# A change to a kernel

A Trainium2 kernel in Tile. Each change is traced through the code before it is run; then its result is given, and at the end why.

## The inputs

From the reference program:

~~~python
D_MODEL = 1024
BATCH = 1
SEQ = 256
DEPTH = 2
GRID_W = 64
CTX_LEN = 256
CHUNK = 128
Q_BLOCK = 128
ROPE_BASE = 10000.0
EPS = 1e-6
BRANCH_DIM = D_MODEL // 2
N_BRANCH = 4
CONV_DIM = BRANCH_DIM
CONV_WIDTH = 31
SSM_INNER = BRANCH_DIM
SSM_HEAD_DIM = 64
SSM_HEADS = SSM_INNER // SSM_HEAD_DIM
SSM_GROUPS = 2
SSM_STATE = 128
SSM_CONV = 5
SSM_XBC = SSM_INNER + 2 * SSM_GROUPS * SSM_STATE
RET_HEADS = 4
RET_QK_DIM = 64
RET_INNER = BRANCH_DIM
RET_V_DIM = RET_INNER // RET_HEADS
MLA_HEADS = 8
MLA_NOPE = 64
MLA_ROPE = 32
MLA_V = BRANCH_DIM // MLA_HEADS
MLA_Q_RANK = 384
MLA_KV_RANK = 256
MLA_INNER = MLA_HEADS * MLA_V
FFN_DIM = ((8 * D_MODEL // 3 + 255) // 256) * 256
IN_SPLITS = (
    2 * CONV_DIM,
    SSM_INNER, SSM_XBC, 2 * SSM_HEADS,
    RET_HEADS * RET_QK_DIM, RET_HEADS * RET_QK_DIM, RET_INNER, RET_INNER,
    MLA_Q_RANK, MLA_KV_RANK, MLA_ROPE,
    N_BRANCH * D_MODEL,
)
N_IN = sum(IN_SPLITS)
kernel_name = 'hybrid_gated_parallel_dit_block'
~~~

The reference program's inputs, by name, type and shape:

~~~text
x: float32 [1, 256, 1024]
c: float32 [1, 1024]
ctx: float32 [1, 256, 1024]
c_ctx: float32 [1024]
w_ada: float32 [2, 1024, 6144]
b_ada: float32 [2, 6144]
norm1_g: float32 [2, 1024]
norm2_g: float32 [2, 1024]
w_in: float32 [2, 1024, 8880]
conv_w: float32 [2, 31, 512]
conv_b: float32 [2, 512]
conv_ln_g: float32 [2, 512]
conv_ln_b: float32 [2, 512]
ssm_conv_w: float32 [2, 5, 1024]
ssm_conv_b: float32 [2, 1024]
ssm_dt_bias: float32 [2, 2, 8]
ssm_a_log: float32 [2, 2, 8]
ssm_d: float32 [2, 8]
ssm_norm_g: float32 [2, 512]
ret_decay: float32 [2, 2, 4]
ret_gn_g: float32 [2, 512]
ret_gn_b: float32 [2, 512]
mla_q_norm_g: float32 [2, 384]
mla_kv_norm_g: float32 [2, 256]
mla_w_uq: float32 [2, 384, 768]
mla_w_ukv: float32 [2, 256, 1024]
w_branch: float32 [2, 4, 512, 1024]
w_out: float32 [2, 1024, 1024]
w_ffn_in: float32 [2, 1024, 5632]
w_ffn_out: float32 [2, 2816, 1024]
final_norm_g: float32 [1024]
~~~

## The kernel

This version passes the check below. Parts that the changes do not touch are left out, as marked.

~~~python
import itertools
from collections import deque
from contextlib import ExitStack
import numpy as np
import concourse.bass as bass
import concourse.tile as tile
from concourse import mybir
from concourse._compat import with_exitstack
F32 = mybir.dt.float32
F32R = mybir.dt.float32r
I32 = mybir.dt.int32
AF = mybir.ActivationFunctionType
ALU = mybir.AluOpType
AX = mybir.AxisListType
D = 1024
KD = D // 128
SEQ = 256
T = 512
L = 2
GRID_W = 64
EPS = 1e-6
CW = 31
FFN = 2816
KF = FFN // 128
ALL = slice(None)
NSLOT = 70
NRAW, NBUF = 6, 3
NLOAD, AHEAD = 3, 2
NMM = 4
FP = ("m", "sr")
MIX = ("smr c", "smr c")
LOOK = (7e3, 3e3)
PACE = (1.4, 1.5)
GATES = (2, 16)
SIZES = (1024, 512, 1024, 16, 256, 256, 512, 512, 384, 256, 32, 4096)
OFF = {}
# ... lines 37 to 40 left out
PCOL = {}
# ... lines 42 to 47 left out
NPAR = _o
CCOL = {}
# ... lines 50 to 54 left out
NCON = _o
def ffn_groups(l):
    return [(0, 11), (11, 22)] if l == 0 else [(0, 22)]
def n_blocks():
    return L * (70 * KD + 18 + 16 + 128 + 64 + 3 * KD * KF + 32) + (L - 1) * (64 + 11 * KD)
NCHUNK = (n_blocks() + 7) // 8
def ar(o, n=128):
    return np.arange(o, o + n)
def heads(first, n, stride, off, size):
    return np.concatenate([stride * h + off + np.arange(size) for h in range(first, first + n)])
class Wide(tuple):
    pass
class Slots:
    def __init__(self, pool, n):
        self.pool, self.free, self.of, self.k = pool, deque(range(n)), {}, 0
        self.half, self.users = {}, {}
    def _slot(self, shape, dtype):
        i = self.free.popleft()
        self.k += 1
        return i, self.pool.tile(shape, dtype, tag=f"s{i}", name=f"u{self.k}", bufs=1)
# ... lines 75 to 91 left out
    def pair(self, n):
        return self([128, n], F32R), self([128, n], F32R)
    def wide(self, n):
        t = self([128, 2 * n], F32R)
        w = Wide((t[:, 0:n], t[:, n:2 * n]))
        w.both = t
        return w
    def put(self, *ts):
        for t in ts:
            t = t.both if isinstance(t, Wide) else t
            if isinstance(t, (tuple, list)):
                self.put(*t)
                continue
            i = self.of.pop(id(t))[0]
            self.users[i] -= 1
            if self.users[i] == 0:
                for d, (j, _) in list(self.half.items()):
                    if j == i:
                        del self.half[d]
                self.free.append(i)
@with_exitstack
def trunk(ctx: ExitStack, tc: tile.TileContext, xin: bass.AP, cin: bass.AP, par: bass.AP, con: bass.AP,
          w_ada: bass.AP, wst: bass.AP, out: bass.AP, wlist: list):
    nc = tc.nc
    V, G = nc.vector, nc.gpsimd
# ... lines 117 to 119 left out
        def activation(o, *a, **k):
            clk["act"] += 130 + 0.85 * width(o)
            nc.scalar.activation(o, *a, **k)
        @staticmethod
        def copy(o, i):
            clk["act"] += 130 + 0.85 * width(o)
            nc.scalar.copy(o, i)
    who = {"now": 0, "last": None}
    class PE:
        @staticmethod
        def _place(i):
            if who["now"]:
                if who["last"] is not None:
                    tc.add_manual_dep(i.ins, who["last"].ins.name,
                                      mybir.DependencyInfo(mybir.DependencyClass.NoSync, mybir.DependencyReason.DATA),
                                      reason="no sooner than its place in the program")
            else:
                who["last"] = i
        @staticmethod
        def matmul(*a, **k):
            PE._place(nc.tensor.matmul(*a, **k))
        @staticmethod
        def transpose(*a, **k):
            PE._place(nc.tensor.transpose(*a, **k))
    PS = bass.MemoryType.PSUM
    cpool = ctx.enter_context(tc.tile_pool(name="const", bufs=1))
    ppool = ctx.enter_context(tc.tile_pool(name="par", bufs=2))
    wpool = ctx.enter_context(tc.tile_pool(name="w", bufs=NBUF))
    upool = ctx.enter_context(tc.tile_pool(name="u", bufs=1))
    small = ctx.enter_context(tc.tile_pool(name="small", bufs=4))
    psm = ctx.enter_context(tc.tile_pool(name="psm", bufs=NMM, space=PS))
    psx = ctx.enter_context(tc.tile_pool(name="psx", bufs=8 - NMM, space=PS))
    U = Slots(upool, NSLOT)
    dpool = ctx.enter_context(tc.tile_pool(name="dram", bufs=1, space=bass.MemoryType.DRAM))
    spill = dpool.tile([128, KD, SEQ], F32, name="spill")
    cnt = [0]
    def nm(s):
        cnt[0] += 1
        return f"{s}_{cnt[0]}"
    def mm():
        return psm.tile([128, 512], F32, tag="mm", name=nm("mm"))
    def mx():
        return psx.tile([128, 512], F32, tag="mx", name=nm("mx"))
    def sm(shape, tag, dtype=F32, bufs=2):
        return small.tile(shape, dtype, tag=tag, name=nm(tag), bufs=bufs)
    def width(o):
        n_ = 1
        for d_ in o.shape[1:]:
            n_ *= d_
        return n_
    def stt(o, i0, s, i1, op0, op1):
        clk["dve"] += 65 + 1.17 * width(o)
        V.scalar_tensor_tensor(out=o, in0=i0, scalar=s, in1=i1, op0=op0, op1=op1)
    def tt(o, i0, i1, op):
        clk["dve"] += 65 + 1.1 * width(o)
        V.tensor_tensor(out=o, in0=i0, in1=i1, op=op)
    def red(o, i, op):
        clk["dve"] += 65 + 1.15 * width(i)
        V.tensor_reduce(out=o, in_=i, axis=AX.X, op=op)
    def ts(o, i0, s1, op0, s2=None, op1=None):
        clk["dve"] += 65 + 0.8 * width(o)
        if op1 is None:
            V.tensor_scalar(out=o, in0=i0, scalar1=s1, scalar2=None, op0=op0)
        else:
            V.tensor_scalar(out=o, in0=i0, scalar1=s1, scalar2=s2, op0=op0, op1=op1)
    MUL, ADD, SUB, MAX = ALU.mult, ALU.add, ALU.subtract, ALU.max
    def split(hi, lo, src, scale=None):
        if scale is None:
            A.copy(hi, src)
            tt(lo, src, hi.bitcast(F32), SUB)
        else:
            A.activation(hi, src, AF.Copy, scale=scale)
            stt(lo, src, scale, hi.bitcast(F32), MUL, SUB)
    def mm3(o, ah, al, bh, bl, start, stop):
        clk["pe"] += 1.26 * width(o)
        PE.matmul(o, ah, bh, start=start, stop=False, skip_group_check=True)
        PE.matmul(o, ah, bl, start=False, stop=False, skip_group_check=True)
        PE.matmul(o, al, bh, start=False, stop=stop, skip_group_check=True)
    clk = {"pe": 0.0, "dve": 0.0, "act": 0.0}
    def mmx(o, a, b, start, stop):
        if len(a) == 2:
            mm3(o, a[0], a[1], b[0], b[1], start, stop)
        else:
            clk["pe"] += 1.68 * width(o)
            PE.matmul(o, a[0], b[0], start=start, stop=stop, skip_group_check=True)
    def mmp(o, c, a, b, start, stop):
        clk["pe"] += 2 * 0.94 * width(b[0])
        for e in range(2):
            r = slice(64 * e, 64 * e + 64)
            PE.matmul(o[r, c], a[:, r], b[e], start=start, stop=stop, tile_position=(0, 64 * e), skip_group_check=True)
    def cut(op, *idx):
        return tuple(t[idx] for t in op)
# ... lines 212 to 233 left out
    c_raw = cpool.tile([128, KD, 2], F32, name="c_raw")
    A.dma_start(c_raw, cin)
    nres = CCOL["delta"][0]
    cons = cpool.tile([128, nres], F32, name="cons")
    A.dma_start(cons[:, 0:128], con[:, 0:128])
    def C(n):
        o, s = CCOL[n]
        return cons[:, o:o + s]
    params = []
    for l in range(L):
        t = cpool.tile([128, NPAR], F32, name=f"par{l}")
# ... lines 245 to 247 left out
    one = cpool.tile([128, 1], F32, name="one")
    G.memset(one, 1.0)
    cs = cpool.tile([128, KD, 32], F32, name="cs")
    G.memset(cs, 0.0)
    pick = cpool.tile([128, 2, 32], F32, name="pick")
# ... lines 253 to 255 left out
    ct = cpool.tile([128, KD, 2], F32, name="ct")
    A.activation(ct, c_raw, AF.Tanh, scale=0.5)
    stt(ct, ct, 1.0, c_raw, ADD, MUL)
    ts(cs[:, :, 0:2], ct, 0.5, MUL)
    W = {"ahead": AHEAD, "pos": 0, "dma": 0, "split": 0, "raw": {}, "hl": {}}
    def w_load(chunk):
        while W["dma"] <= min(chunk, NCHUNK - 1):
            t = wpool.tile([128, 1024], F32, tag="raw", name=nm("raw"), bufs=NRAW)
            nc.sync.dma_start(t, wst[W["dma"]])
            W["raw"][W["dma"]] = t
            W["dma"] += 1
    def w_ensure(chunk):
        while W["split"] <= min(chunk + W["ahead"], NCHUNK - 1):
            c = W["split"]
            w_load(c + NLOAD)
            hi = wpool.tile([128, 1024], F32R, tag="whi", name=nm("whi"))
            lo = wpool.tile([128, 1024], F32R, tag="wlo", name=nm("wlo"))
            with tc.high_priority():
                raw_ = W["raw"].pop(c)
                A.copy(hi, raw_)
                for o_ in (0, 512):
                    tt(lo[:, o_:o_ + 512], raw_[:, o_:o_ + 512], hi[:, o_:o_ + 512].bitcast(F32), SUB)
            W["hl"][c] = (hi, lo)
            W["hl"].pop(c - 8, None)
            W["split"] += 1
    def w_take(blocks, align=1):
        W["pos"] = (W["pos"] + align - 1) // align * align
        pos = W["pos"]
        wlist.append((pos, blocks))
        W["pos"] += len(blocks)
        return pos
    def w_block(b, n=1):
        w_ensure(b // 8)
        hi, lo = W["hl"][b // 8]
        o = (b % 8) * 128
        return hi[:, o:o + 128 * n], lo[:, o:o + 128 * n]
    def linear(arr, nk, cols, X, N, k0=0, c0=0):
        pos = w_take([(arr, k0 + k, cols) for k in range(nk)])
        ps = mm()
        c = slice(c0, c0 + N)
        for k in range(nk):
            wh, wl = w_block(pos + k)
            mm3(ps[:, c], wh, wl, X[k][0][:, c], X[k][1][:, c], k == 0, k == nk - 1)
        return ps
    def linear_wide(arr, nk, cols, X, k0=0):
        pos = w_take([(arr, k0 + k, cols) for k in range(nk)])
        ps = mm()
        clk["pe"] += 1.26 * SEQ * nk
        for k in range(nk):
            wh, wl = w_block(pos + k)
            PE.matmul(ps, wh, X[k].both, start=k == 0, stop=False, skip_group_check=True)
            PE.matmul(ps[:, 0:SEQ], wl, X[k][0], start=False, stop=k == nk - 1, skip_group_check=True)
        return ps[:, 0:SEQ], ps[:, SEQ:2 * SEQ]
    def linears_by_stream(specs, X, n):
# ... lines 310 to 313 left out
        for s in range(n):
            c = slice(s * SEQ, (s + 1) * SEQ)
            for i, ps in enumerate(pss):
                for k in range(KD):
                    wh, wl = w_block(pos[i] + k)
# ... lines 319 to 323 left out
    mods = [ppool.tile([128, 48, 2], F32, tag="mod", name=f"mod{l}") for l in range(L)]
    def ada_finish(l, c0, w, ps):
        sb, n = U([128, w]), w // 128
        A.copy(sb, ps[:, 0:w])
        p2 = mx()
        for b in range(n):
            PE.transpose(p2[:, b * 128:(b + 1) * 128], sb[:, b * 128:(b + 1) * 128], ident)
        U.put(sb)
        o, t0 = PCOL["bada"][0], c0 // 128
        bd = params[l][:, o + t0:o + t0 + 4 * n]
        tt(mods[l][:, t0:t0 + 4 * n, :].rearrange("p (j b) s -> p j b s", j=4),
           p2[:, 0:w].rearrange("p (b j m) -> p j b m", b=n, j=4)[:, :, :, 0:2],
           bd.rearrange("p (j b) -> p j b", j=4).unsqueeze(3).to_broadcast([128, 4, n, 2]), ADD)
    def ada_load(l, c0, w):
        tl = []
        for k in range(KD):
            for o in range(c0, c0 + 4 * w, 512):
                t = U([128, 512])
                nc.sync.dma_start(t, w_ada[l, k * 128:(k + 1) * 128, o:o + 512])
                tl.append(t)
        return tl
    def ada_now(l, c0, w, tl):
        ps, n = mx(), w // 128
        for k in range(KD):
            for j in range(4):
                o = j * w % 512
                PE.matmul(ps[32 * j:32 * j + 32, 0:w], cs[:, k, :], tl[k * n + j * w // 512][:, o:o + w], start=k == 0,
                          stop=k == KD - 1, tile_position=(0, 32 * j), skip_group_check=True)
            U.put(tl[k * n:(k + 1) * n])
        ada_finish(l, c0, w, ps)
    def ada_steps(l, c0, streams):
        w, acc, some = 256, {}, 2 // len(streams)
        for k0 in range(0, KD, some):
            tl = []
            for k in range(k0, k0 + some):
                t = wpool.tile([128, 1024], F32, tag="raw", name=nm("raw"), bufs=NRAW)
                nc.sync.dma_start(t, w_ada[l, k * 128:(k + 1) * 128, c0:c0 + 1024])
                tl.append((k, t))
            yield
            for (k, t), s, h in itertools.product(tl, streams, range(2)):
                th, c = t[:, 512 * h:512 * h + 512], cs[:, k, s:s + 1]
                if k == 0:
                    acc[s, h] = U([128, 512])
                    ts(acc[s, h], th, c, MUL)
                else:
                    stt(acc[s, h], th, c, acc[s, h], MUL, ADD)
        yield
        ps = mx()
        who["now"] += 2
        for i, s in enumerate(streams):
            for j in range(4):
                PE.matmul(ps[32 * j:32 * j + 32, 0:w], pick[:, s, :], acc[s, j // 2][:, j % 2 * w:j % 2 * w + w],
                          start=i == 0, stop=i == len(streams) - 1, tile_position=(0, 32 * j), skip_group_check=True)
        who["now"] -= 2
        for t in acc.values():
            U.put(t)
        ada_finish(l, c0, w, ps)
        yield
    def rsqrt(v, shape):
        y, s, ti = sm(shape, "rs_y"), sm(shape, "rs_s"), sm(shape, "rs_i", I32)
        with tc.high_priority():
            ts(ti, v.bitcast(I32), 1, ALU.logical_shift_right)
            ts(y.bitcast(I32), ti, -1, MUL, 0x5F3759DF, ADD)
            tt(s, y, y, MUL)
            tt(s, s, v, MUL)
# ... lines 389 to 394 left out
    def tok_sums(sums, N):
        nb = N // 128
        p = mx()
        for i, tiles in enumerate(sums):
            for b in range(nb):
                for j, t in enumerate(tiles):
                    PE.matmul(p[:, i * nb + b:i * nb + b + 1], t[:, b * 128:(b + 1) * 128], one, start=j == 0,
                              stop=j == len(tiles) - 1, skip_group_check=True)
        return p[:, 0:len(sums) * nb].rearrange("p (i b) -> p i b", b=nb)
    def rstd_of(sums, N, n, merge=True):
        shape = [128, len(sums), N // 128]
        if merge:
            r = sm(shape, "toks")
            for i, tiles in enumerate(sums):
                if len(tiles) == 2:
                    t = tiles.pop()
# ... lines 411 to 415 left out
                red(r[:, i, :], p[:, :N].rearrange("p (b t) -> p b t", t=128), ADD)
            ts(r, r, 1.0 / n, MUL, EPS, ADD)
            return rsqrt(r, shape)
        r = sm(shape, "toks")
        ts(r, tok_sums(sums, N), 1.0 / n, MUL, EPS, ADD)
        return rsqrt(r, shape)
    def bcast(r, N):
        p = mx()
        for b in range(N // 128):
            PE.transpose(p[:, b * 128:(b + 1) * 128], r[:, b:b + 1].to_broadcast([128, 128]), ident)
        return p
    def sq_add(acc, src, N):
        t = U([128, N])
        A.activation(t[:, :N], src, AF.Square)
        acc = acc or []
        if len(acc) < 2:
            return acc + [t]
        tt(acc[0][:, :N], acc[0][:, :N], acc[1][:, :N], ADD)
        U.put(acc[1])
        return [acc[0], t]
    def stats(acc):
        rs = rstd_of([acc], SEQ, D, False)
        U.put(acc)
        return bcast(rs[:, 0, :], SEQ)
    def modulation(l, gname, ct0):
        o, _ = PCOL[gname]
        a = sm([128, KD, 2], "moda")
        stt(a, mods[l][:, ct0 + 8:ct0 + 16, :], 1.0, params[l][:, o:o + 8].unsqueeze(2).to_broadcast([128, 8, 2]), ADD, MUL)
        return a, mods[l][:, ct0:ct0 + 8, :]
    def norm_apply(hx, src, s, rb, ab):
        c = slice(s * SEQ, (s + 1) * SEQ)
        for k in range(KD):
            y = U([128, SEQ])
            hi, lo = hx[k]
            b = ab[1][:, k, s:s + 1]
            stt(y, src[k][:, c], ab[0][:, k, s:s + 1], rb[:, 0:SEQ], MUL, MUL)
            A.activation(hi[:, c], y, AF.Identity, bias=b)
            stt(lo[:, c], y, b, hi[:, c].bitcast(F32), ADD, SUB)
            U.put(y)
    fill = deque()
    def filler(n=1):
        for _ in range(n):
            while fill:
                try:
                    next(fill[0])
                    break
                except StopIteration:
                    fill.popleft()
    def interleave(lin, others, lookahead):
        gens, done = [lin, *others], set()
# ... lines 466 to 489 left out
    for k in range(KD):
        for s in range(2):
            accs[s] = sq_add(accs[s], xs[k][:, s * SEQ:(s + 1) * SEQ], SEQ)
    rbs = [stats(a_) for a_ in accs]
    tl = ada_load(0, 0, 512)
    w_load(1)
    nc.sync.dma_start(cons[:, 128:], con[:, 128:nres])
    ada_now(0, 0, 512, tl)
    for c0 in range(2048, 6144, 1024):
        fill.append(ada_steps(0, c0, (0, 1)))
    ab = modulation(0, "n1g", 0)
    hx = [U.pair(T) for _ in range(KD)]
# ... lines 502 to 504 left out
    for l in range(L):
        last = l == L - 1
        ns = 1 if last else 2
        N = SEQ * ns
        nb = N // 128
# ... lines 510 to 512 left out
        def P(n, i=0, w=1):
            o, _ = PCOL[n]
            return prm[:, o + i:o + i + w]
        if not last:
            for c0 in range(0, 5120, 1024):
                fill.append(ada_steps(l + 1, c0, (0, 1) if c0 < 2048 else (0,)))
        convw = ppool.tile([128, 4 * CW], F32, tag="convw", name=nm("convw"))
        ts(convw, P("convw", 0, 4 * CW), 0.5, MUL)
        dpar = ppool.tile([128, 24], F32, tag="dpar", name=nm("dpar"))
        ts(dpar[:, 0:4], P("ssmd", 0, 4), 0.5, MUL)
        ts(dpar[:, 4:8], P("ssmg", 0, 4), 0.5, MUL)
        ts(dpar[:, 8:12], P("lnb", 0, 4), 0.5, MUL)
        na = ppool.tile([128, 16], F32, tag="na", name=nm("na"))
        A.activation(na, P("alog", 0, 16), AF.Exp)
        ts(na, na, -1.0, MUL)
        lg = ppool.tile([128, 4, 8], F32, tag="lg", name=nm("lg"))
        A.activation(lg[:, 0, :], P("rdec", 0, 8), AF.Exp)
        ts(lg[:, 1, :], lg[:, 0, :], -256.0, MUL)
        ts(lg[:, 2, :], lg[:, 0, :], -1.0, MUL)
        br, R, E = {}, {}, {}
        def win(name, i, n, cols=None):
            return linear(("w_in", l), KD, ar(OFF[name] + 128 * i) if cols is None else cols, hx, n)
        def silu2(ps_, n):
            t_ = U([128, n])
            with tc.high_priority():
                A.activation(t_[:, :n], ps_[:, :n], AF.Tanh, scale=0.5)
                stt(t_[:, :n], t_[:, :n], 1.0, ps_[:, :n], ADD, MUL)
            return t_
        def taps(dst, src, n, w0, nt, b):
            s_ = n // SEQ
            dv, sv = (t_[:, :n].rearrange("p (s t) -> p s t", s=s_) for t_ in (dst, src))
            h_ = nt // 2
            ts(dst[:, :n], src[:, :n], w0(h_), MUL, b, ADD)
            yield
            for d in [x for m in range(1, h_ + 1) for x in (m, -m)]:
                a_, b_ = max(0, -d), SEQ - max(0, d)
                stt(dv[:, :, a_:b_], sv[:, :, a_ + d:b_ + d], w0(h_ + d), dv[:, :, a_:b_], MUL, ADD)
                yield
        def lin():
# ... lines 552 to 554 left out
            def zs():
                for i in range(4):
                    R["z", i] = silu2(win("z", i, N), N)
                    yield f"+z{i}"
# ... lines 559 to 578 left out
            for name, nt, n, gn in (("ckv", 2, T, "kvng"), ("cq", 3, N, "qng")):
                a_ = None
                for i in range(nt):
                    ps = win(name, i, n)
                    t = U([128, n])
                    with tc.high_priority():
                        A.copy(t[:, :n], ps[:, :n])
                    a_ = sq_add(a_, t[:, :n], n)
                    R[name, i] = t
                    yield None
                R[name] = rank_norm(name, nt, n, gn, a_)
                yield f"+{name}"
            if not last:
# ... lines 592 to 616 left out
            for b in range(4):
                m, t = sm([128, 4], "vmean"), U([128, 512])
                pvv = pv[b].rearrange("p (h v) -> p h v", h=4)
                red(m, pvv, ADD)
                ts(m, m, 1.0 / 128, MUL)
                tt(t.rearrange("p (h v) -> p h v", h=4), pvv, m.unsqueeze(2).to_broadcast([128, 4, 128]), SUB)
                R["rv", b] = operand(fr, t, [128, 512])
            yield "+rv"
            mg = [None] * 8
            for h in range(4):
                R["rg", h] = silu2(win("rg", h, N), N)
                yield f"+rg{h}"
            order = (1, 3, 2, 0)
            gates, todo = deque(), deque((i, f) for i in order for f in range(8))
            def gate(ahead):
                while todo and len(gates) < ahead:
                    i_, f_ = todo.popleft()
                    pg = win("gate", 8 * i_ + f_, N)
                    t_ = U([128, N])
                    A.activation(t_[:, :N], pg[:, :N], AF.Tanh, scale=0.5)
                    gates.append(t_)
                    yield
            yield from gate(GATES[l])
            for n, i in enumerate(order):
                yield f"br{i}"
                bx = []
                for t in br[i]:
                    hi, lo = U.pair(N)
                    split(hi[:, :N], lo[:, :N], t[:, :N], 0.5 if i in (0, 2) else None)
                    U.put(t)
                    bx.append((hi, lo))
                for f in range(8):
                    yield from gate(GATES[l] + 1 if n < 3 else len(todo))
                    t = gates.popleft()
                    pb = linear(("w_branch", l, i), 4, ar(128 * f), bx, N)
                    with tc.high_priority():
                        stt(t[:, :N], t[:, :N], 1.0, pb[:, :N], ADD, MUL)
                        if n == 0:
                            mg[f] = t
                        else:
                            tt(mg[f][:, :N], mg[f][:, :N], t[:, :N], ADD)
                            U.put(t)
                    if n == 3:
                        t = mg[f]
                        if f == 7:
                            U.put(hx)
                        hi, lo = U.pair(N)
                        split(hi[:, :N], lo[:, :N], t[:, :N], 0.5)
                        U.put(t)
                        mg[f] = (hi, lo)
                    filler()
                    yield None
                U.put(bx)
            R["mo"] = mg
        def ssm():
            yield "misc"
            misc = R["misc"]
            p = mx()
            for b in range(4):
                PE.transpose(p[:, b * 16:(b + 1) * 16], misc[0:16, b * 128:(b + 1) * 128], ident[0:16, 0:16])
            tmp = U([128, 8, 4, 16])
            z, e, q, s2, la = (tmp[:, i] for i in range(5))
            cum, dt = tmp[:, 5:8], sm([128, 4, 16], "dt", bufs=1)
            tt(z, p[:, 0:64].rearrange("p (b h) -> p b h", b=4), P("dtb", 0, 16).unsqueeze(1).to_broadcast([128, 4, 16]), ADD)
            stt(e, z, -1.0, z, MUL, MAX)
            A.activation(e, e, AF.Exp, scale=-1.0)
            ts(q, e, 2.0, ADD)
            V.reciprocal(q, q)
            tt(e, e, q, MUL)
            tt(s2, e, e, MUL)
            ts(q, s2, 1.0 / 17, MUL)
            for d in (15, 13, 11, 9, 7, 5, 3):
                stt(q, q, 1.0 / d, s2, ADD, MUL)
            stt(e, q, 1.0, e, ADD, MUL)
            ts(z, z, 0.0, MAX)
            stt(dt, e, 2.0, z, MUL, ADD)
            tt(la, dt, na.unsqueeze(1).to_broadcast([128, 4, 16]), MUL)
            p = mx()
            for i, mname in enumerate(("triu", "tril", "ones")):
                PE.matmul(p[:, 64 * i:64 * i + 64], C(mname), la.rearrange("p b h -> p (b h)"), start=True, stop=True,
                          skip_group_check=True)
            A.copy(cum, p[:, 0:192].rearrange("p (i b h) -> p i b h", i=3, b=4))
            lc, std, nlc, st = (sm([128, 4, 16], n_, bufs=1) for n_ in ("lc", "std", "nlc", "st"))
            ld = sm([128, 4, 16], "ld", bufs=1)
            ts(ld, dt, 1e-37, MAX)
            A.activation(ld, ld, AF.Ln)
            V.tensor_copy(lc[:, :, 0:8], cum[:, 0, :, 0:8])
            V.tensor_copy(lc[:, :, 8:16], cum[:, 1, :, 8:16])
            tt(st[:, :, 0:8], cum[:, 1, :, 0:8], la[:, :, 0:8], SUB)
            tt(st[:, :, 8:16], cum[:, 0, :, 8:16], la[:, :, 8:16], SUB)
            tot = cum[:, 2]
            ts(nlc, lc, -1.0, MUL)
            tt(std, ld, st, ADD)
            ac, eq = (sm([128, 2, 16], n_, bufs=1) for n_ in ("ac", "eq"))
            V.tensor_copy(ac, std[:, 2:4, :])
            tt(ac[:, 0, 0:8], std[:, 2, 0:8], tot[:, 3, 0:8], ADD)
            tt(ac[:, 1, 8:16], std[:, 3, 8:16], tot[:, 2, 8:16], ADD)
            V.tensor_copy(eq, lc[:, 0:2, :])
            tt(eq[:, 1, 0:8], lc[:, 1, 0:8], tot[:, 0, 0:8], ADD)
            tt(eq[:, 0, 8:16], lc[:, 0, 8:16], tot[:, 1, 8:16], ADD)
            p, p2 = mx(), mx()
            for b in range(nb):
                PE.transpose(p[0:16, b * 128:(b + 1) * 128], lc[:, b, :], ident)
            for b in range(2):
                PE.transpose(p2[0:16, b * 128:(b + 1) * 128], eq[:, b, :], ident)
            U.put(tmp)
            r1, r2 = U([16, N]), U([16, 256])
            A.copy(r1[:, :N], p[0:16, :N])
            A.copy(r2, p2[0:16, :SEQ])
            drow = dpool.tile([16, 768], F32, tag="drow", name=nm("drow"))
            A.dma_start(drow[:, 0:N], r1[:, :N])
            A.dma_start(drow[:, 512:768], r2)
            U.put(r1, r2)
            yield
            Y, accs = [], []
            for g in range(2):
                u, xt = {}, {}
                for c in (2 * g, 2 * g + 1, 4 + g, 6 + g):
                    yield f"xbc{c}"
                    n = N if c >= 6 else T
                    y, t = U([128, n]), U([128, n])
                    for _ in taps(y, R["xbc", c], n, lambda j: P("scw", c * 5 + j), 5, P("scb", c)):
                        pass
                    U.put(R.pop(("xbc", c)))
                    A.activation(t[:, :n], y[:, :n], AF.Tanh, scale=0.5)
                    stt(y[:, :n], t[:, :n], 1.0, y[:, :n], ADD, MUL)
                    U.put(t)
                    if c < 4:
                        u[c] = y
                        p = mx()
                        for b in range(4):
                            PE.transpose(p[:, b * 128:(b + 1) * 128], y[:, b * 128:(b + 1) * 128], ident)
                        xt[c] = operand(True, p, [128, 512], 0.5)[0]
                    elif c < 6:
                        bo = operand(fs, y, [128, n])
                    else:
                        co = operand(fs, y, [128, n])
                    yield
                gt = []
                for kst, qst in ((0, 0), (1, 0), (1, 1))[:1 + ns]:
                    p = mx()
                    for kb in range(2):
                        ks = slice((2 * kst + kb) * 128, (2 * kst + kb + 1) * 128)
                        qs = slice(qst * SEQ, (qst + 1) * SEQ)
                        mmx(p[:, kb * SEQ:(kb + 1) * SEQ], cut(bo, ALL, ks), cut(co, ALL, qs), True, True)
                    t = U([128, 512])
                    A.activation(t, p, AF.Copy, scale=0.25)
                    gt.append(t)
                U.put(bo, co)
                gxx, gcx = gt[0], gt[1]
                gcc = gt[2] if ns == 2 else None
                for hh in range(4):
                    h = 4 * g + hh
                    pr = h // 2
                    if h % 2 == 0:
                        we = []
                    pf, pb, pq = U([128, N]), U([128, N]), U([128, 2, 256])
                    A.dma_start(pf[:, :N], drow[h, 0:N].partition_broadcast(128))
                    A.dma_start(pb[:, :N], drow[8 + h, 0:N].partition_broadcast(128))
                    A.dma_start(pq, drow[h:16:8, 512:768].partition_broadcast(128))
                    ws = []
                    for s in range(ns):
                        c0 = s * SEQ
                        k0, k1 = 2 * s, 2 * s + 1
                        a_, t, w = U([128, 4, 128]), U([128, 2, 128]), U([128, 512])
                        w4 = w.rearrange("p (a b) -> p a b", a=4)
                        l0, l1 = slice(c0, c0 + 128), slice(c0 + 128, c0 + 256)
                        ts(a_[:, 0], pf[:, l0], nlc[:, k0, h:h + 1], ADD, ld[:, k0, h:h + 1], ADD)
                        ts(a_[:, 3], pf[:, l1], nlc[:, k1, h:h + 1], ADD, ld[:, k1, h:h + 1], ADD)
                        ts(a_[:, 2], pb[:, l0], nlc[:, k0, 8 + h:9 + h], ADD, ld[:, k0, 8 + h:9 + h], ADD)
                        ts(a_[:, 1], pb[:, l1], nlc[:, k1, 8 + h:9 + h], ADD, ld[:, k1, 8 + h:9 + h], ADD)
                        G.affine_select(out=a_[:, 0:4:3], in_=a_[:, 0:4:3], pattern=[[0, 2], [1, 128]],
                                        compare_op=ALU.is_ge, fill=-1e5, base=0, channel_multiplier=-1)
                        G.affine_select(out=a_[:, 1:3], in_=a_[:, 1:3], pattern=[[0, 2], [-1, 128]],
                                        compare_op=ALU.is_ge, fill=-1e5, base=0, channel_multiplier=1)
                        A.activation(w4[:, 1], pf[:, l1], AF.Exp, bias=std[:, k0, h:h + 1])
                        A.activation(w4[:, 2], pb[:, l0], AF.Exp, bias=std[:, k1, 8 + h:9 + h])
                        A.activation(w4[:, 0:4:3], a_[:, 0:2], AF.Exp)
                        A.activation(t, a_[:, 2:4], AF.Exp)
                        tt(w4[:, 0:4:3], w4[:, 0:4:3], t, ADD)
                        U.put(a_, t)
                        tt(w, w, gxx if s == 0 else gcc, MUL)
                        ws.append(w)
                    w, t = U([128, 512]), U([128, 512])
                    for j in range(2):
                        js = slice(j * SEQ, (j + 1) * SEQ)
                        A.activation(w[:, js], pq[:, 0], AF.Exp, bias=ac[:, j, h:h + 1])
                        A.activation(t[:, js], pq[:, 1], AF.Exp, bias=ac[:, j, 8 + h:9 + h])
                    U.put(pf, pb, pq)
                    tt(w, w, t, ADD)
                    U.put(t)
                    tt(w, w, gcx, MUL)
                    we.append((ws, w))
                    yield
                    if h % 2 == 0:
                        continue
                    py = mx()
                    for s in range(ns):
                        parts = [(2 * s + j, [w_[0][s] for w_ in we], j) for j in range(2)]
                        if s == 0:
                            parts += [(2 + j, [w_[1] for w_ in we], j) for j in range(2)]
                        for i, (kb, wo, j) in enumerate(parts):
                            js = slice(j * SEQ, (j + 1) * SEQ)
                            mmp(py, slice(s * SEQ, (s + 1) * SEQ), xt[pr][:, kb * 128:(kb + 1) * 128],
                                [w_[:, js] for w_ in wo], i == 0, i == len(parts) - 1)
                    U.put(*we)
                    Y.append(U([128, N]))
                    stt(Y[-1][:, :N], u[pr][:, :N], dpar[:, pr:pr + 1], py[:, :N], MUL, ADD)
                    U.put(u[pr], xt[pr])
                    yield
                U.put(gt)
                a_ = None
                for i in (2 * g, 2 * g + 1):
                    yield f"z{i}"
                    zz = R.pop(("z", i))
                    tt(Y[i][:, :N], Y[i][:, :N], zz[:, :N], MUL)
                    U.put(zz)
                    a_ = sq_add(a_, Y[i][:, :N], N)
                accs.append(a_)
            rs = rstd_of(accs, N, 4 * 256)
            U.put(accs)
            for g in range(2):
                rb = bcast(rs[:, g, :], N)
                for i in (2 * g, 2 * g + 1):
                    stt(Y[i][:, :N], Y[i][:, :N], dpar[:, 4 + i:5 + i], rb[:, :N], MUL, MUL)
            br[1] = Y
            yield "+br1"
        def rope(X, perm, cname, sname):
            p_ = mx()
            PE.matmul(p_[:, :SEQ], C(perm), X[:, :SEQ], start=True, stop=True)
            t_ = U([128, SEQ])
            tt(t_[:, :SEQ], p_[:, :SEQ], C(sname), MUL)
            tt(X[:, :SEQ], X[:, :SEQ], C(cname), MUL)
            tt(X[:, :SEQ], X[:, :SEQ], t_[:, :SEQ], ADD)
            U.put(t_)
        def ret():
            rk, rq = [], []
            for name, n, lst in (("rk", T, rk), ("rq", N, rq)):
                for i in range(2):
                    yield f"{name}{i}"
                    X = R.pop((name, i))
                    rope(X, "perma", "cosr", "sinr")
                    lst.append(operand(fr, X, [128, n]))
            dl, adl = U([128, 384]), U([128, 384])
            for t, n_ in ((dl, "delta"), (adl, "adelta")):
                A.dma_start(t, con[:, CCOL[n_][0]:CCOL[n_][0] + 384])
            yield "rv"
            ys, sq = [], []
            for h in range(4):
                r = slice(64 * (h % 2), 64 * (h % 2) + 64)
                qo, ko = rq[h // 2], rk[h // 2]
                sm_, sc_, t1, t2 = (U([128, 384]) for _ in range(4))
                nf, nbk = lg[:, 2, h:h + 1], lg[:, 2, 4 + h:5 + h]
                A.activation(sm_, adl, AF.Exp, scale=nf)
                A.activation(t1, adl, AF.Exp, scale=nbk)
                G.affine_select(out=sm_, in_=sm_, pattern=[[1, 384]], compare_op=ALU.is_ge, fill=0.0, base=-128,
                                channel_multiplier=-1)
                G.affine_select(out=t1, in_=t1, pattern=[[-1, 384]], compare_op=ALU.is_ge, fill=0.0, base=128,
                                channel_multiplier=1)
                tt(sm_, sm_, t1, ADD)
                A.activation(sc_, dl, AF.Exp, scale=nf, bias=lg[:, 1, h:h + 1])
                A.activation(t2, dl, AF.Exp, scale=lg[:, 0, 4 + h:5 + h], bias=lg[:, 1, 4 + h:5 + h])
                tt(sc_, sc_, t2, ADD)
                U.put(t1, t2)
                wt = []
                p = mx()
                for kb in range(2):
                    ks = slice(kb * 128, (kb + 1) * 128)
                    mmx(p[:, kb * SEQ:(kb + 1) * SEQ], cut(ko, r, ks), cut(qo, r, slice(0, SEQ)), True, True)
# ... lines 886 to 889 left out
                for kb, o in ((2, 128), (3, 0)):
# ... lines 891 to 894 left out
                    stt(w[:, 0:SEQ], p[:, 0:SEQ], 0.125, sc_[:, o:o + SEQ], MUL, MUL)
                    if ns == 2:
                        stt(w[:, SEQ:N], p[:, SEQ:N], 0.125, sm_[:, o:o + SEQ], MUL, MUL)
                    wt.append(operand(fr, w, [128, N]))
# ... lines 899 to 926 left out
            yield "+br2"
        def rank_norm(name, nt, n, gname, a_):
            rs_ = rstd_of([a_], n, 128 * nt)
            U.put(a_)
            rb_ = bcast(rs_[:, 0, :], n)
            res_ = []
            for i in range(nt):
                t_ = R.pop((name, i))
                hi_, lo_ = U.pair(n)
                stt(t_[:, :n], t_[:, :n], P(gname, i), rb_[:, :n], MUL, MUL)
                split(hi_[:, :n], lo_[:, :n], t_[:, :n])
                U.put(t_)
                res_.append((hi_, lo_))
            return res_
        def mla():
# ... lines 942 to 965 left out
            def softmax(p, n):
                m, sm1, pe = sm([128, n], f"smx{n}"), sm([128, n], f"sms{n}"), U([128, 512])
                V.tensor_reduce(out=m, in_=p.rearrange("p (b t) -> p b t", b=n), axis=AX.X, op=MAX, negate=True)
                clk["dve"] += 65 + 1.15 * width(p)
                for b in range(n):
                    c_ = slice(b * 512 // n, (b + 1) * 512 // n)
                    A.activation(pe[:, c_], p[:, c_], AF.Exp, bias=m[:, b:b + 1], accum_out=sm1[:, b:b + 1])
                V.reciprocal(sm1, sm1)
                for b in range(n):
                    c_ = slice(b * 512 // n, (b + 1) * 512 // n)
                    A.activation(pe[:, c_], pe[:, c_], AF.Copy, scale=sm1[:, b:b + 1])
                return pe
            def first(kt, qt):
                px = []
                for lb in range(2):
# ... lines 981 to 983 left out
                    px.append(softmax(p, 1))
                if ns == 2:
                    p = mx()
                    for lb in range(2):
# ... lines 988 to 992 left out
            def second(px):
                pt = []
                for srcs in ([(px[0], 0), (px[1], 0)], [(px[0], 256), (px[1], 256)],
                             [(px[-1], 0), (px[-1], 256)])[:1 + ns]:
                    p = mx()
                    for k2 in range(2):
                        for lb, (t_, o) in enumerate(srcs):
                            PE.transpose(p[:, k2 * SEQ + lb * 128:k2 * SEQ + (lb + 1) * 128],
                                         t_[:, o + k2 * 128:o + (k2 + 1) * 128], ident)
                    pt.append(operand(True, p, [128, 512])[0])
                U.put(px)
                return pt
            def third(pr, pts):
                vs = slice(pr * 128, (pr + 1) * 128)
                py = mx()
                for kb in range(4):
                    js = slice((kb % 2) * SEQ, (kb % 2 + 1) * SEQ)
                    mmp(py, slice(0, SEQ), va[kb][:, vs], [t_[kb // 2][:, js] for t_ in pts], kb == 0, kb == 3)
                if ns == 2:
                    for k2 in range(2):
                        js = slice(k2 * SEQ, (k2 + 1) * SEQ)
                        mmp(py, slice(SEQ, T), va[2 + k2][:, vs], [t_[2][:, js] for t_ in pts], k2 == 0, k2 == 1)
                U.put(pts)
                outs.append(U([128, N]))
                A.copy(outs[-1][:, :N], py[:, :N])
            for rt in range(2):
                ps = linear(("mla_w_uq", l), 3, heads(4 * rt, 4, 96, 64, 32), cq, N)
                X = U([128, N])
                A.copy(X[:, :N], ps[:, :N])
                rope(X, "permb", "cosm", "sinm")
                for pr in (2 * rt, 2 * rt + 1):
                    psk = linear(("mla_w_ukv", l), 2, heads(2 * pr, 2, 128, 0, 64), ckv, T)
                    kk = []
                    for e_ in range(2):
# ... lines 1027 to 1030 left out
                        else:
                            split(ko[0][0:64, :], ko[1][0:64, :], rows)
                        for t_, s_ in zip(ko, kr):
                            (A if fm else G).dma_start(t_[64:96, :], s_[64:96, :])
                        kk.append(ko)
                    psq = linear(("mla_w_uq", l), 3, heads(2 * pr, 2, 96, 0, 64), cq, N)
# ... lines 1037 to 1061 left out
        def conv():
# ... lines 1063 to 1065 left out
            for i in (0, 2):
                yield f"gated{i + 1}"
                gens = [taps(hs[i + e_], R["gated", i + e_], N,
                             lambda j, o=(i + e_) * CW: convw[:, o + j:o + j + 1], CW, P("convb", i + e_))
                        for e_ in range(2)]
                for n_, _ in enumerate(zip(*gens)):
                    if n_ % 2:
                        yield
                U.put(R.pop(("gated", i)), R.pop(("gated", i + 1)))
            t = U([128, N])
            tt(t[:, :N], hs[0][:, :N], hs[1][:, :N], ADD)
            for i in (2, 3):
                tt(t[:, :N], t[:, :N], hs[i][:, :N], ADD)
            m = sm([128, 1, nb], "mean")
            ts(m, tok_sums([[t]], N), 1.0 / 512, MUL)
            U.put(t)
            mb = bcast(m[:, 0, :], N)
            a_ = None
            for i in range(4):
                tt(hs[i][:, :N], hs[i][:, :N], mb[:, :N], SUB)
                a_ = sq_add(a_, hs[i][:, :N], N)
            yield
            rs = rstd_of([a_], N, 512)
            U.put(a_)
            rb = bcast(rs[:, 0, :], N)
            for i in range(4):
                t = U([128, N])
                y = hs[i][:, :N]
                stt(y, y, P("lng", i), rb[:, :N], MUL, MUL)
                A.activation(t[:, :N], y, AF.Tanh, scale=0.5, bias=dpar[:, 8 + i:9 + i])
                A.activation(y, y, AF.Identity, bias=P("lnb", i))
                stt(y, t[:, :N], 1.0, y, ADD, MUL)
                U.put(t)
            br[0] = hs
            yield "+br0"
        def chain(*gens):
            for g in gens:
                yield from g()
# ... lines 1104 to 1112 left out
        def residual(f, ps_, ct0, s):
            c_ = slice(s * SEQ, (s + 1) * SEQ)
            with tc.high_priority():
                stt(xs[f][:, c_], ps_[:, c_], mod[:, ct0 + f, s:s + 1], xs[f][:, c_], MUL, ADD)
            return xs[f][:, c_]
        def out_by_stream(arr, X, nk, k0, ct0, norm):
            nx = None
            tl_ = ada_load(l, 5 * D, 256) if last and norm is not None else None
            for s in range(ns):
                acc_ = None
                for f in range(8):
                    ps_ = (linear_wide(arr, nk, ar(128 * f), X, k0) if isinstance(X[0], Wide) else
                           linear(arr, nk, ar(128 * f), X, SEQ, k0, s * SEQ))
                    if isinstance(X[0], Wide):
                        residual(f, ps_[1], ct0, s)
# ... lines 1128 to 1146 left out
        for a, b in grp:
            act = []
            def whole(halves_):
                t_ = U([128, SEQ])
                with tc.high_priority():
                    A.copy(t_, halves_[1])
                    tt(t_, t_, halves_[0], ADD)
                return t_
            def swi(pa, pg):
                if last:
                    pa, pg = whole(pa), whole(pg)
                t_, two = silu2(pg, N), U.wide(N) if last else U.pair(N)
                hi_, lo_ = two
                tt(t_[:, :N], t_[:, :N], pa[:, :N], MUL)
                if last:
                    U.put(pa, pg)
                split(hi_[:, :N], lo_[:, :N], t_[:, :N], 0.5)
                U.put(t_)
                act.append(two)
                filler()
            fin = ("w_ffn_in", l)
            j = a
            if a == 0 and ns == 2:
                pa0, pg0, pa1 = linears_by_stream([(fin, ar(0)), (fin, ar(FFN)), (fin, ar(128))], hx, 2)
                swi(pa0, pg0)
# ... lines 1172 to 1179 left out
            if b < KF:
                for f in range(8):
                    ps = linear(("w_ffn_out", l), b - a, ar(128 * f), act, N, a)
                    for s in range(ns):
                        residual(f, ps, 40, s)
                    filler()
            else:
                U.put(hx)
                while fill and not last:
                    filler()
                r = out_by_stream(("w_ffn_out", l), act, b - a, a, 40, None if last else (l + 1, "n1g", 0))
# ... lines 1191 to 1200 left out
        o, _ = PCOL["fing"]
        A.activation(xs[k][:, 0:SEQ], xs[k][:, 0:SEQ], AF.Copy, scale=params[0][:, o + k:o + k + 1])
    for b in range(2):
        for h in range(2):
# ... lines 1205 to 1209 left out
            else:
                ts(y, p, rs[:, 0, b:b + 1], MUL)
            nc.sync.dma_start(out[b * 128:(b + 1) * 128, h * 512:(h + 1) * 512], y)
    assert W["pos"] <= 8 * NCHUNK
def _tiles(a):
    return np.ascontiguousarray(a.reshape(-1, 128).T)
def _constants():
    c = np.zeros((128, NCON), np.float32)
    def put(n, v):
        o, s = CCOL[n]
        c[:, o:o + s] = v
# ... lines 1221 to 1233 left out
    for suf, rot in (("r", 64), ("m", 32)):
        rows = SEQ // GRID_W
        row = np.repeat(np.arange(rows, dtype=np.float32), GRID_W)
        col = np.tile(np.arange(GRID_W, dtype=np.float32), rows)
# ... lines 1238 to 1249 left out
        def put(n, v):
            o, s = PCOL[n]
            p[l][:, o:o + s] = v
# ... lines 1253 to 1272 left out
def _stream(inp, wlist):
    w = np.zeros((NCHUNK, 128, 8, 128), np.float32)
    for pos, blocks in wlist:
        for i, (arr, k, cols) in enumerate(blocks):
            a = inp[arr[0]]
            for j in arr[1:]:
# ... lines 1279 to 1287 left out
def kernel(**inputs):
# ... lines 1289 to 1301 left out
    args = [nc.dram_tensor(n, getattr(a, "shape", a), F32, kind="ExternalInput").ap() for n, a in arrays.items()]
    args.append(nc.dram_tensor("y_out", (SEQ, D), F32, kind="ExternalOutput").ap())
# ... lines 1304 to 1310 left out
~~~

## The check

Each version is built for the chip and then run in the instruction-level simulator with its race detector on. The run must end, and the outputs must be finite and agree with the reference within bounds. A version can fail by a data race, a semaphore race, a deadlock, NaN or inf, wrong values, a read of memory that it has not written, or a refusal by the build. The simulator fills memory that was never written with NaN and refuses most reads of bytes that still belong to an earlier tile. Tile gives a tile its slot at its first write; tiles of one tag take their slots in the order in which the code first writes them, while other ready work may be reordered; a deadlock over slots is found when the kernel is built.

## Change 1, to the kernel above

~~~diff
--- before.py
+++ after.py
@@ -696,7 +696,7 @@
                 PE.matmul(p[:, 64 * i:64 * i + 64], C(mname), la.rearrange("p b h -> p (b h)"), start=True, stop=True,
                           skip_group_check=True)
             A.copy(cum, p[:, 0:192].rearrange("p (i b h) -> p i b h", i=3, b=4))
-            lc, std, nlc, st = (sm([128, 4, 16], n_, bufs=1) for n_ in ("lc", "std", "nlc", "st"))
+            lc, std, nld, st = (sm([128, 4, 16], n_, bufs=1) for n_ in ("lc", "std", "nld", "st"))
             ld = sm([128, 4, 16], "ld", bufs=1)
             ts(ld, dt, 1e-37, MAX)
             A.activation(ld, ld, AF.Ln)
@@ -705,7 +705,7 @@
             tt(st[:, :, 0:8], cum[:, 1, :, 0:8], la[:, :, 0:8], SUB)
             tt(st[:, :, 8:16], cum[:, 0, :, 8:16], la[:, :, 8:16], SUB)
             tot = cum[:, 2]
-            ts(nlc, lc, -1.0, MUL)
+            tt(nld, ld, lc, SUB)
             tt(std, ld, st, ADD)
             ac, eq = (sm([128, 2, 16], n_, bufs=1) for n_ in ("ac", "eq"))
             V.tensor_copy(ac, std[:, 2:4, :])
@@ -778,23 +778,21 @@
                     for s in range(ns):
                         c0 = s * SEQ
                         k0, k1 = 2 * s, 2 * s + 1
-                        a_, t, w = U([128, 4, 128]), U([128, 2, 128]), U([128, 512])
+                        t, w = U([128, 2, 128]), U([128, 512])
                         w4 = w.rearrange("p (a b) -> p a b", a=4)
                         l0, l1 = slice(c0, c0 + 128), slice(c0 + 128, c0 + 256)
-                        ts(a_[:, 0], pf[:, l0], nlc[:, k0, h:h + 1], ADD, ld[:, k0, h:h + 1], ADD)
-                        ts(a_[:, 3], pf[:, l1], nlc[:, k1, h:h + 1], ADD, ld[:, k1, h:h + 1], ADD)
-                        ts(a_[:, 2], pb[:, l0], nlc[:, k0, 8 + h:9 + h], ADD, ld[:, k0, 8 + h:9 + h], ADD)
-                        ts(a_[:, 1], pb[:, l1], nlc[:, k1, 8 + h:9 + h], ADD, ld[:, k1, 8 + h:9 + h], ADD)
-                        G.affine_select(out=a_[:, 0:4:3], in_=a_[:, 0:4:3], pattern=[[0, 2], [1, 128]],
-                                        compare_op=ALU.is_ge, fill=-1e5, base=0, channel_multiplier=-1)
-                        G.affine_select(out=a_[:, 1:3], in_=a_[:, 1:3], pattern=[[0, 2], [-1, 128]],
-                                        compare_op=ALU.is_ge, fill=-1e5, base=0, channel_multiplier=1)
+                        A.activation(w4[:, 0], pf[:, l0], AF.Exp, bias=nld[:, k0, h:h + 1])
+                        A.activation(w4[:, 3], pf[:, l1], AF.Exp, bias=nld[:, k1, h:h + 1])
+                        G.affine_select(out=w4[:, 0:4:3], in_=w4[:, 0:4:3], pattern=[[0, 2], [1, 128]],
+                                        compare_op=ALU.is_ge, fill=0.0, base=0, channel_multiplier=-1)
+                        A.activation(t[:, 0], pb[:, l0], AF.Exp, bias=nld[:, k0, 8 + h:9 + h])
+                        A.activation(t[:, 1], pb[:, l1], AF.Exp, bias=nld[:, k1, 8 + h:9 + h])
+                        G.affine_select(out=t, in_=t, pattern=[[0, 2], [-1, 128]],
+                                        compare_op=ALU.is_ge, fill=0.0, base=0, channel_multiplier=1)
                         A.activation(w4[:, 1], pf[:, l1], AF.Exp, bias=std[:, k0, h:h + 1])
                         A.activation(w4[:, 2], pb[:, l0], AF.Exp, bias=std[:, k1, 8 + h:9 + h])
-                        A.activation(w4[:, 0:4:3], a_[:, 0:2], AF.Exp)
-                        A.activation(t, a_[:, 2:4], AF.Exp)
                         tt(w4[:, 0:4:3], w4[:, 0:4:3], t, ADD)
-                        U.put(a_, t)
+                        U.put(t)
                         tt(w, w, gxx if s == 0 else gcc, MUL)
                         ws.append(w)
                     w, t = U([128, 512]), U([128, 512])
~~~

### Trace

1. The diff, hunk by hunk.
 - Hunk 1: the small-pool tile of tag "nlc" becomes tag "nld", same shape [128, 4, 16], bufs=1.
 - Hunk 2: `ts(nlc, lc, -1.0, MUL)` becomes `tt(nld, ld, lc, SUB)`.
 - Hunk 3: in the head loop, `a_` (a U slot of [128, 4, 128]) is gone. Four `ts` on DVE and two Exp on ACT become four Exp writing `w4[:, 0]`, `w4[:, 3]`, `t[:, 0]`, `t[:, 1]`, with bias from `nld`. The two `G.affine_select` move after the Exp, with fill 0.0, on `w4[:, 0:4:3]` and `t`. `U.put(a_, t)` becomes `U.put(t)`.

2. Hunk 1, names. Remaining uses of `nlc`: the printed uses were the `ts` definition and the four `ts` of the loop, all replaced. The left-out parts of `ssm` are none; its body is printed whole from `def ssm` to `yield "+br1"`. `nlc` is local to `ssm`, so no NameError arises. Tag "nld" has one tile per call of `ssm`, thus one per layer, as "nlc" had. The size is 4*16*4 = 256 bytes per partition either way, so space is unchanged.

3. Hunk 2, order of writes. `ld` is written by `ts(ld, dt, 1e-37, MAX)` and `A.activation(ld, ld, AF.Ln)`, both before the new line. `lc` is written in halves by two `V.tensor_copy`, columns 0:8 and 8:16, both before. So all 16 columns of 4 blocks are written. `tt(nld, ld, lc, SUB)` is ld - lc in fp32, two SBUF inputs at partition 0, no quadrant mismatch. The old exponent was pf + nlc + ld = pf - lc + ld, the same up to rounding.
 `ld` is still read by `tt(std, ld, st, ADD)`. It was also read in the loop; that read goes away, so its release comes earlier. Tile derives the release from actual accessors, so this is harmless.

4. Hunk 3, index mapping. Old: a_[0] = forward of l0 with k0, a_[3] = forward of l1 with k1; a_[2] = backward of l0 with k0, a_[1] = backward of l1 with k1. Selects: `a_[:, 0:4:3]` (0 and 3) got the forward mask, `a_[:, 1:3]` (1 and 2) the backward mask. Then `w4[:, 0:4:3] = exp(a_[:, 0:2])`: w4[0] = exp(a_0) forward l0; w4[3] = exp(a_1) backward l1. `t = exp(a_[:, 2:4])`: t[0] = exp(a_2) backward l0; t[1] = exp(a_3) forward l1. The sum gave w4[0] = fwd l0 + bwd l0, w4[3] = bwd l1 + fwd l1.
 New: w4[0] = fwd l0 (k0), w4[3] = fwd l1 (k1), both forward-masked; t[0] = bwd l0 (k0), t[1] = bwd l1 (k1), both backward-masked. The sum is w4[0] = fwd l0 + bwd l0, w4[3] = fwd l1 + bwd l1. The same quantities.

5. Masks. Forward: base 0, channel_multiplier -1, pattern [[0,2],[1,128]] keeps where q - p >= 0; backward keeps p - q >= 0. Unchanged. Fill 0.0 stands where exp(-1e5) = 0 stood. Equal result.

6. Does Exp now see unmasked arguments that overflow? Forward exponent: lc[q] - lc[p] + ld[p], with lc the cumulative sum of la. la = dt*na, na = -exp(alog) is negative, so lc decreases; for q < p the difference is the positive sum of |la| over p - q steps, up to 127 steps. Formerly fill -1e5 hid these before Exp. An fp32 exp overflows above about 88.7.
 How large can the sum be? dt = softplus(z + dtb), |la| = dt * exp(alog). The values of alog and dtb come through `P("alog", ...)` and `P("dtb", ...)` from packed inputs; their range is set by the reference initialisation, which is not printed. With an ordinary state-space start, exp(alog) between 1 and 16 and dt around 0.001 to 0.1, the largest head gives 0.1*16*127 = 203, above 88. With zero alog and dt near softplus(0) = 0.693, 127*0.693 = 88.0; and then ld = ln 0.693 = -0.37 lowers it slightly. Input-driven z adds spread: dt near 0.8 on average already passes 88. So overflow is plausible, yet depends on the inputs.

7. Hints in the printed code about magnitude. `ts(ld, dt, 1e-37, MAX)` guards ln(0), meaning dt may be tiny; softplus is computed with a log1p series accurate everywhere. `lg` for retention is separate. The masking by -1e5 before Exp is the form that is safe against big positive exponents, but it does not prove they occur. The printed lines do not bound |la|.

8. If overflow occurs, what follows? exp gives +inf in the w4 or t corner. affine_select replaces those elements with the fill; it selects rather than multiplies, so inf does not spread as 0*inf. The output after select is finite: kept exponents are lc[q] - lc[p] + ld[p] with q >= p, which are <= ld[p], so exp <= dt. The final values therefore are right even if inf was there for a while.
 The question is whether the check catches an inf "on the way". The check's wording requires finite outputs, and the listed failure names NaN or inf in an output or on the way. An instruction-level simulator that tests each instruction's output for finiteness would stop at the Exp. The Trainium skill does not say what the simulator does there; on the chip, Exp of a large input goes to its saturation result.

9. Rounding. Old: (pf + nlc) + ld, with pf - lc exact-ish cancellation before ld is added. New: pf + (ld - lc): ld - lc rounds at the magnitude of lc. With |lc| up to a few hundred, one ulp is about 1.5e-5 to 3e-5, giving relative errors near 3e-5 in a weight. lc itself carries rounding of that size through the PE sums. The off-diagonal weights already use such a bias, `std`. Not a failure by itself unless the bounds are extremely tight.
 ACT computes fma(x, scale, bias) with a single rounding, so the addition of the bias adds no further loss.

10. Ordering and legality. Exp writes `w4[:, 0]`, `w4[:, 3]` (ACT), then GpSimd rewrites them in place, then DVE reads them with t. Tile tracks the RAW and WAW edges. The select's operands are in SBUF, so GpSimd is legal. `w4[:, 0:4:3]` gives indices 0 and 3, shape [128, 2, 128]; `t` has [128, 2, 128]. Both match pattern [2, 128]. The bias is a [128, 1] SBUF slice. In-place affine_select was used before on the same kind of AP, and on `sm_` in `ret`.
 First writes: all four 128-column groups of `w` are written before `tt(w, w, ...)`: 0 and 3 by Exp, 1 and 2 by the std Exp. `t` both halves written.

11. Slots. U slots in use fall by one per s; `U.put(t)` returns exactly what was taken besides w, which stays in `ws`. The FIFO `free.popleft` order shifts, but allocation remains program order; each later tile waits for the earlier tile's accessors, all of which precede it in program order. Removing one tile cannot exhaust the slots. The half-slot part of `__call__` is left out; both old and new shapes of t and w already occurred. DVE clk accounting drops for four `ts`, and ACT's grows; this alters the interleave choices, whose code is partly left out, but choices only reorder generators whose waits are by "+name" marks.

12. Weighing. Structure, indices, masks, names and slots close. The riskiest new access is the Exp into `w4[:, 0]` and `t[:, 1]` over the unmasked triangle: with steps of la around 0.7 or more, the sum over 127 tokens passes 88 and yields inf, though the select line with `fill=0.0` removes it before any use. The parameter range is unseen. An inf on the way counts as a failure, and moving the mask behind the exponential removes the only guard. Softplus outputs averaging 0.7 with exp(alog) of at least 1 are ordinary for this block, so an inf at the Exp is the more likely forecast; a pass remains possible if dt starts small.

Verdict before the run: it produces NaN or inf (chance of passing: 42 in 100).

### Result

The version produced NaN or inf.

~~~text
NonfiniteError: dt.float32@u110_914_set:[[512, 128], [1, 128]]_acted has 4650 nonfinite elements, 28.38134765625%
~~~

## Trying a fix

Steps 6 and 12 found it. Partition step 512 with 128 columns fits the Exp into `w4[:, 0]` or `w4[:, 3]`; 4650 of its 16384 elements are nonfinite, within the 8128 that the select would drop. Both masks must precede Exp.

~~~diff
--- before.py
+++ after.py
@@ -782,12 +782,13 @@
                         w4 = w.rearrange("p (a b) -> p a b", a=4)
                         l0, l1 = slice(c0, c0 + 128), slice(c0 + 128, c0 + 256)
-                        A.activation(w4[:, 0], pf[:, l0], AF.Exp, bias=nld[:, k0, h:h + 1])
-                        A.activation(w4[:, 3], pf[:, l1], AF.Exp, bias=nld[:, k1, h:h + 1])
-                        G.affine_select(out=w4[:, 0:4:3], in_=w4[:, 0:4:3], pattern=[[0, 2], [1, 128]],
-                                        compare_op=ALU.is_ge, fill=0.0, base=0, channel_multiplier=-1)
-                        A.activation(t[:, 0], pb[:, l0], AF.Exp, bias=nld[:, k0, 8 + h:9 + h])
-                        A.activation(t[:, 1], pb[:, l1], AF.Exp, bias=nld[:, k1, 8 + h:9 + h])
-                        G.affine_select(out=t, in_=t, pattern=[[0, 2], [-1, 128]],
-                                        compare_op=ALU.is_ge, fill=0.0, base=0, channel_multiplier=1)
+                        pf2, pb2 = (x_[:, c0:c0 + 256].rearrange("p (a b) -> p a b", a=2) for x_ in (pf, pb))
+                        G.affine_select(out=w4[:, 0:4:3], in_=pf2, pattern=[[0, 2], [1, 128]],
+                                        compare_op=ALU.is_ge, fill=-1e5, base=0, channel_multiplier=-1)
+                        G.affine_select(out=t, in_=pb2, pattern=[[0, 2], [-1, 128]],
+                                        compare_op=ALU.is_ge, fill=-1e5, base=0, channel_multiplier=1)
+                        A.activation(w4[:, 0], w4[:, 0], AF.Exp, bias=nld[:, k0, h:h + 1])
+                        A.activation(w4[:, 3], w4[:, 3], AF.Exp, bias=nld[:, k1, h:h + 1])
+                        A.activation(t[:, 0], t[:, 0], AF.Exp, bias=nld[:, k0, 8 + h:9 + h])
+                        A.activation(t[:, 1], t[:, 1], AF.Exp, bias=nld[:, k1, 8 + h:9 + h])
                         A.activation(w4[:, 1], pf[:, l1], AF.Exp, bias=std[:, k0, h:h + 1])
                         A.activation(w4[:, 2], pb[:, l0], AF.Exp, bias=std[:, k1, 8 + h:9 + h])
~~~

The selects copy `pf` and `pb` into `w4` and `t` with -1e5 outside the mask, so Exp sees at most about `ld` inside it and a hugely negative number outside. The bias `nld` is too small to lift -1e5 near zero. `pf` and `pb` stay intact for the `std` lines, and no slot is added. Remaining risks are the rounding of `ld - lc` and a select whose input and output differ in stride; both look small. Chance of passing: 90 in 100.

The patched version passed the check.

The run confirms that masking `pf` and `pb` before Exp removes the nonfinite values and keeps the outputs in bounds; the patched version was not run on a chip. It cures the fault and keeps `nld`, the dropped `ts` and no `a_`; only the later mask with `fill=0.0` is given up. "Both masks must precede Exp" is too strong: a cap on the exponent before Exp would also do. Whether the message also fits `t` rests on left-out slot code.

## Why change 1 failed

The deciding rule comes from the message: a nonfinite activation result is refused, even where a later select would overwrite it. Before the change, the two selects on `a_` put `fill=-1e5` in place of the large positive exponents, so Exp met only kept exponents of at most `ld` and the fill. `nld` was not at fault.

Whether a chip would be harmed is unclear: the kept elements are finite, but the printed lines do not show that the select discards an inf cleanly, and this was not run.

The trace in hindsight. Step 6 decided it: it asked what Exp sees once the mask comes later. One statement in step 8 is false: the printed check lists only "NaN or inf" and does not say "in an output or on the way", and step 12 builds on that wording. Step 6's 203 and 88.0 recount correctly, but its ranges for `dt` and `alog` were guesses. If the overflow reached evenly across the tokens, the count of 4650 points to about 2.7 per token, far beyond its 0.693 case.

Step 8 left open whether the checker tests each instruction, and relied on the select discarding inf. The first result settles the first only for an activation, whose own output was refused, and does not settle the second: in the patched version the select meets no inf. Steps 6 and 7 left the size of `la` open; the first result shows that it is large enough to overflow. Step 9 judged the rounding of `ld - lc` harmless, and the patched version, which keeps `nld`, passed within the bounds.

To carry over. When a change moves a causal mask from before an exponential to after it, bound the exponent on the side that was masked, because the overflow is refused at the activation even if the mask later overwrites it.
